# A change to a kernel

A Trainium2 kernel in raw Bass. Each change is traced through the code before it is run; then its result is given, and at the end why.

## The inputs

From the reference program:

~~~python
D_MODEL = 1024
BATCH = 1
SEQ = 512
DEPTH = 2
GRID_W = 64
CTX_LEN = 256
N_MOD = 9
D_FF = 2816
RMS_EPS = 1e-6
A_HEADS = 8
A_KV_HEADS = 2
A_HEAD_DIM = 64
WINDOW = 128
BLOCK = WINDOW
ROPE_BASE = 10000.0
B_HEADS = 4
B_DK = 64
B_DV = 128
B_GATE_RANK = 16
B_GATE_NORM = 16.0
B_CHUNK = 64
POOL_WINDOWS = (2, 4, 8, 16)
POOL_GROUP = D_MODEL // len(POOL_WINDOWS)
A_Q = A_HEADS * A_HEAD_DIM
A_KV = A_KV_HEADS * A_HEAD_DIM
B_QK = B_HEADS * B_DK
B_V = B_HEADS * B_DV
PROJ_SIZES = (A_Q, A_KV, A_KV, B_QK, B_QK, B_V, B_V, 2 * B_GATE_RANK)
PROJ_DIM = A_Q + 2 * A_KV + 2 * B_QK + 2 * B_V + 2 * B_GATE_RANK
MIX_OUT = A_Q + B_V
DEPTH_2 = 1
M_HEADS = 4
M_V_DIM = 128
M_QK_DIM = 64
M_CHUNK = 64
WINDOWS = (128, 512, 2048)
DILATIONS = (1, 4, 16)
ROT_DIM = A_HEAD_DIM // 4
ROPE_THETA = 500000.0
MIX_WIDTH = M_HEADS * M_V_DIM + A_HEADS * A_HEAD_DIM
IN_COLS = sum(IN_SPLITS)
HALF_STEP = 0.5
EPS = 1e-6
NEG_INF = -1e30
_drawn_inputs = setup_inputs
def setup_inputs(seed=0):
    out = dict(first_inputs(seed))
    for name, value in second_inputs(seed + 1).items():
        if name != "x":
            out[name + "_2"] = value
    return out
def setup_inputs(seed=0):
    import zlib
    import numpy as np
    out = dict(_drawn_inputs(seed))
    spreads = {}
    factors = {'b_mod': 3.782,
     'w_a2_f': 4.567,
     'b_a_f': 8.0,
     'w_a2_b': 3.524,
     'b_a_b': 8.0,
     'sink': 8.0,
     'gla_g': 7.691,
     'b_ada_2': 2.859,
     'g_ffn1_2': 8.0,
     'g_mix_2': 8.0,
     'g_q_2': 8.0,
     'g_k_2': 8.0,
     'g_mh_2': 64.0,
     'g_ffn2_2': 23.354,
     'g_final_2': 8.437}
    for name, (base, spread) in spreads.items():
        noise = np.random.default_rng([zlib.crc32(name.encode()), seed]).standard_normal(out[name].shape)
        drawn = base * np.exp(spread * noise) if base else spread * noise
        out[name] = jnp.asarray(drawn.astype(out[name].dtype))
    for name, factor in factors.items():
        out[name] = (out[name] * factor).astype(out[name].dtype)
    return out
~~~

## The kernel

This version passes the check below. Parts that the changes do not touch are left out, as marked.

~~~python
from collections import namedtuple
from contextlib import ExitStack
import numpy as np
import concourse.bass as bass
from concourse import mybir
F32 = mybir.dt.float32
F32R = mybir.dt.float32r
BF16 = mybir.dt.bfloat16
I32 = mybir.dt.int32
ALU = mybir.AluOpType
ACT = mybir.ActivationFunctionType
AXX = mybir.AxisListType.X
D = 1024
T = 512
# ... lines 15 to 19 left out
NUNIT = 5
# ... lines 21 to 32 left out
AQ, AK, AV, GQ, GK, GV, GR, GZ = 0, 4, 5, 6, 8, 10, 14, 18
MQ, MK, MV, MO, MG, DQ, DK, DV = 0, 2, 4, 8, 12, 13, 17, 21
NIN2 = 25
Tok = namedtuple("Tok", "sem value")
NONE = Tok(None, 0)
class Sig:
    def __init__(self, sem):
        self.sem, self.n = sem, 0
    def next(self, by=1):
        self.n += by
        return Tok(self.sem, self.n)
class Eng:
    def __init__(self, e):
        self.e, self.passed = e, {}
    def wait_ge(self, sem, value):
        if value > self.passed.get(id(sem), 0):
            self.e.wait_ge(sem, value)
            self.passed[id(sem)] = value
class Step:
    def tensor(self, pe):
        pass
    def scalar(self, act):
        pass
    def vector(self, dve):
        pass
# ... lines 58 to 67 left out
        self.landed = P.raw[self.slot].next(16)
        self.before, P.inslot[self.slot] = P.inslot[self.slot], self
        self.users = []
class Lent:
    def __init__(self, users):
        self.users = users
class LoadStep(Step):
    def __init__(self, ld):
        self.ld = ld
# ... lines 77 to 83 left out
    def __init__(self, P, name, view, src, by_act):
        self.view, self.src, self.by_act = view, src, by_act
        self.landed = P.s[name].next(16)
# ... lines 87 to 89 left out
    def scalar(self, act):
        if self.by_act:
            act.e.dma_start(self.view, self.src).then_inc(self.landed.sem, 16)
class Unit:
    def __init__(self, P, ld, ring):
        at = ring.places[ring.n % len(ring.places)]
        ring.n += 1
        self.ld = ld
        self.hi, self.lo = ring.WH[:, at, :], ring.WL[:, at, :]
        self.before, ring.at[at] = ring.at.get(at), self
        self.hi_done, self.lo_done = P.s["w_hi"].next(), P.s["w_lo"].next()
        ld.users = [self.hi_done, self.lo_done]
        self.used = NONE
class Ring:
    def __init__(self, WH, WL, places):
        self.WH, self.WL, self.places, self.n, self.at = WH, WL, list(places), 0, {}
    def shrink(self, n):
        size = len(self.places)
        order = [self.places[(self.n - 2 + i) % size] for i in range(size)]
# ... lines 109 to 111 left out
    def __init__(self, P, src, ring, loaded=None):
        self.load = None if loaded else LoadStep(Load(P, src))
        self.u = Unit(P, loaded or self.load.ld, ring)
# ... lines 115 to 123 left out
    def vector(self, dve):
        u = self.u
        dve.wait_ge(*u.hi_done)
        dve.e.tensor_tensor(u.lo, u.ld.view, u.hi.bitcast(F32), ALU.subtract).then_inc(u.lo_done.sem, 1)
def dense(pe, out, u, ws, x, wide, first, last, done=NONE):
# ... lines 129 to 140 left out
        self.P = P
        for _ in range(3):
            self.landed = P.s["const"].next(16)
        P.consts = self.landed
        self.silu = [P.s["cond"].next() for _ in range(3)]
        P.cond = self.silu[-1]
    def sync(self, sp):
        P = self.P
# ... lines 149 to 151 left out
    def tensor(self, pe):
        pe.wait_ge(*self.landed)
    def vector(self, dve):
        dve.wait_ge(*self.landed)
    def gpsimd(self, pool):
        pool.wait_ge(*self.landed)
    def scalar(self, act):
        act.wait_ge(*self.landed)
        for i, n in enumerate(("c", "c_ctx", "c_2")):
            act.e.activation(self.P.SC[:, :, i], self.P.vec(n, 0, 8), ACT.Silu).then_inc(self.silu[i].sem, 1)
class Diag(Step):
    def __init__(self, P, cond, dst):
        self.P, self.cond, self.dst = P, cond, dst
        self.done = P.s["sp_diag"].next()
    def vector(self, dve):
        P = self.P
# ... lines 168 to 172 left out
    def __init__(self, P, diag, half, bank, after=()):
        self.P, self.diag, self.bank, self.after = P, diag, bank, after
        self.dst = diag.dst[:, half * 512:(half + 1) * 512]
        self.summed, self.done = P.s["sp_mm"].next(), P.s["sp_out"].next()
    def tensor(self, pe):
        P = self.P
# ... lines 179 to 181 left out
        pe.e.matmul(P.banks[self.bank], P.ONE, self.dst, start=True, stop=True).then_inc(self.summed.sem, 1)
    def scalar(self, act):
        act.wait_ge(*self.summed)
        act.e.activation(self.dst, self.P.banks[self.bank], ACT.Copy).then_inc(self.done.sem, 1)
class ModRow:
    def __init__(self, P, blk, row):
        self.P, self.blk, self.row = P, blk, row
# ... lines 189 to 192 left out
    def __init__(self, r, f):
        r.ld[f] = Load(r.P, r.src[f])
        super().__init__(r.ld[f])
class ModDot(Step):
    def __init__(self, P, row, f, view, landed, conds):
        self.P, self.row, self.f, self.view, self.landed, self.conds = P, row, f, view, landed, conds
        self.free = P.dotfree[row % 2]
        self.before = P.dotted
        self.spread = [P.spread, P.spread_x]
        self.dump = P.DUMP[:, :]
        self.done = [P.s["mod_dot"].next() for _ in conds]
        P.dotted = self.done[-1]
# ... lines 205 to 215 left out
    def __init__(self, P, k, view, landed, nf):
        self.P, self.k, self.view, self.landed, self.nf = P, k, view, landed, nf
        self.done = P.s["mod_mm"].next()
    def tensor(self, pe):
        P, k = self.P, self.k
# ... lines 221 to 226 left out
class ModDone(Step):
    def __init__(self, P, blk, row, nc, done, nf=0, mul=NONE):
        self.P, self.blk, self.row, self.done, self.nf, self.mul = P, blk, row, done, nf, mul
        self.third, self.jj = row // 3, row % 3
        self.i = 3 * blk + self.third
        self.sums, self.ders = [], []
        for _ in range(nc):
# ... lines 234 to 238 left out
        P.modt[self.i, self.jj] = self.ders[-1] or self.sums[-1]
    def vector(self, dve):
        P, jj, third, blk, row = self.P, self.jj, self.third, self.blk, self.row
        bias = P.vec("b_mod" if blk < 2 else "b_ada_2", (blk if blk < 2 else 0) * 72 + 8 * row, 8)
# ... lines 243 to 245 left out
        for j in range(len(self.sums)):
            nf = self.nf
            M, R = P.MOD[:, self.i, j, 8 * jj:8 * jj + 8], P.DER[:, self.i, :, 8 * j:8 * j + 8]
# ... lines 249 to 262 left out
    def __init__(self, P):
        self.P, self.before = P, P.rooted
        P.rooted = self.done = P.s["root"].next()
    def scalar(self, act):
        P = self.P
        act.wait_ge(*self.before)
        act.e.activation(P.ROOT[:, 0:1], P.EPSC[0:6, :], ACT.Sqrt).then_inc(self.done.sem, 1)
class Sums:
    def __init__(self, P, w):
        self.P, self.w = P, w
        self.sq, self.add, self.free, self.ready = {}, {}, {}, {}
    def plan(self, k, ready):
        P = self.P
        self.free[k] = P.safree if k == 0 else P.sqfree[k % 2]
# ... lines 277 to 283 left out
    def square(self, act, k):
        P, w = self.P, self.w
        act.wait_ge(*self.ready[k])
        act.wait_ge(*self.free[k])
        dst = P.SA[:, 0:w] if k == 0 else P.SQ[:, k % 2, 0:w]
        act.e.activation(dst, P.XT[:, k, 0:w], ACT.Square).then_inc(self.sq[k].sem, 1)
        if k == 7:
            self.root.scalar(act)
    def late(self, dve, k):
# ... lines 293 to 297 left out
class SumX(Step):
    def __init__(self, P, k, landed):
        self.P, self.k, self.landed = P, k, landed
        self.free = P.xadd[k - 2] if k > 2 else (P.xadd[0] if k else NONE)
        self.sq = P.s["sum_sq"].next()
        self.last = P.xadd[k - 1] if k else NONE
        P.xadd[k] = P.s["x_add"].next() if k else self.sq
        P.sat = P.xadd[k]
        if k:
            P.sqfree[k % 2] = P.xadd[k]
    def scalar(self, act):
        P, k = self.P, self.k
# ... lines 310 to 312 left out
        act.e.activation(P.SQ[:, k % 2, :] if k else P.SA[:, :], P.XT[:, k, :], ACT.Square).then_inc(self.sq.sem, 1)
    def gpsimd(self, pool):
        P, k = self.P, self.k
        if k:
            pool.wait_ge(*self.sq)
            pool.wait_ge(*self.last)
            pool.e.tensor_tensor(P.SA[:, :], P.SA[:, :], P.SQ[:, k % 2, :], ALU.add).then_inc(P.xadd[k].sem, 1)
class Newton:
    def __init__(self, P, ss_ready):
        self.ready = ss_ready
        self.v, self.root = P.s["rs_dve"].next(), P.s["rs_act"].next()
        self.inv, self.half, self.prod, self.done = (P.s["rs_dve"].next() for _ in range(4))
    def scalar(self, act, R, V):
        act.wait_ge(*self.v)
        act.e.activation(R, V, ACT.Sqrt).then_inc(self.root.sem, 1)
    def vector(self, dve, R, V, ss, width):
# ... lines 329 to 335 left out
        dve.e.tensor_tensor(V, V, R, ALU.mult).then_inc(self.prod.sem, 1)
        dve.wait_ge(*self.prod)
        dve.e.scalar_tensor_tensor(R, V, 1.5, R, ALU.add, ALU.mult).then_inc(self.done.sem, 1)
class RstdSum(Step):
    def __init__(self, P, nq):
        self.P, self.nq = P, nq
# ... lines 342 to 344 left out
        P.factor = self.newton.done
    def tensor(self, pe):
        P = self.P
        out = P.banks[7][0:6, 256:384]
        pe.wait_ge(*self.sat)
        for q in range(self.nq):
            m = pe.e.matmul(out, P.Z11[:, 5 - q:11 - q], P.SA[:, q * 128:(q + 1) * 128], start=q == 0, stop=True,
                            skip_group_check=q > 0)
        m.then_inc(self.summed.sem, 1)
    def scalar(self, act):
        self.newton.scalar(act, self.P.R6[:, 0:128], self.P.R6[:, 128:256])
    def vector(self, dve):
        P = self.P
        self.newton.vector(dve, P.R6[:, 0:128], P.R6[:, 128:256], P.banks[7][0:6, 256:384], 1024)
class RstdSpread(Step):
    def __init__(self, P, nq):
        self.P, self.nq, self.ready, self.free = P, nq, P.factor, P.downfree
        P.rstd = self.done = P.s["rs_row"].next()
    def tensor(self, pe):
        P = self.P
# ... lines 365 to 367 left out
            m = pe.e.matmul(P.banks[4 + q // 4][:, (q % 4) * 128:(q % 4) * 128 + 128], P.SEL6[:, q, :],
                            P.R6[:, 0:128], start=True, stop=True)
        m.then_inc(self.done.sem, 1)
class H:
    def __init__(self, HH, HL, HC):
        self.HH, self.HL, self.HC = HH, HL, HC
        self.hi, self.lo = {}, {}
    def x(self, k, c0):
        return (self.HH[:, k, :], self.HL[:, k, :]) if c0 == 0 else self.HC[:, k, :]
    def wait(self, pe, k, c0):
# ... lines 378 to 387 stand in the diff
            c0 = segs[at[0]][0]
            h.hi[at[1], c0], h.lo[at[1], c0] = P.s["n_hi"].next(), P.s["n_lo"].next()
            self.free[at] = P.sqfree[at[1] % 2]
            P.sqfree[at[1] % 2] = h.lo[at[1], c0]
        P.downfree = self.scaled[self.order[-1]]
    def parts(self, n, k):
        c0, c1, j = self.segs[n]
        h = self.h
        hh, hl = (h.HH[:, k, :], h.HL[:, k, :]) if c0 == 0 else (h.HC[:, k, 0:TC], h.HC[:, k, TC:2 * TC])
        return c0, c1, j, self.P.SQ[:, k % 2, 0:c1 - c0], hh, hl
    def scalar(self, act):
        for t in self.after:
            act.wait_ge(*t)
        for n, k in self.order:
            c0, c1, j, t_, hh, hl = self.parts(n, k)
            act.wait_ge(*self.scaled[n, k])
            act.e.activation(hh, t_, ACT.Identity, bias=self.P.mod_b(self.mi, k, j)).then_inc(self.h.hi[k, c0].sem, 1)
    def vector(self, dve):
        P, h = self.P, self.h
        def low(n, k):
            c0, c1, j, t_, hh, hl = self.parts(n, k)
            dve.wait_ge(*h.hi[k, c0])
            dve.e.scalar_tensor_tensor(hl, t_, P.mod_b(self.mi, k, j), hh.bitcast(F32),
                                       ALU.add, ALU.subtract).then_inc(h.lo[k, c0].sem, 1)
        for t in self.after:
            dve.wait_ge(*t)
        dve.wait_ge(*self.rstd)
        dve.wait_ge(*P.modt[self.mi, 0])
        dve.wait_ge(*P.modt[self.mi, 1])
        for i, (n, k) in enumerate(self.order):
            c0, c1, j, t_, hh, hl = self.parts(n, k)
# ... lines 419 to 424 left out
class FinalNorm(Step):
    def __init__(self, P, gname, sums):
        self.P, self.gname, self.sums, self.rstd = P, gname, sums, P.rstd
        self.done = []
# ... lines 429 to 434 left out
        P.downfree = self.done[-1]
    def scalar(self, act):
        if self.sums:
            for k in range(8):
                self.sums.square(act, k)
    def vector(self, dve):
        P = self.P
        dve.wait_ge(*self.rstd)
# ... lines 443 to 448 left out
    def sync(self, sp):
        if not self.sums:
            for k in range(8):
                sp.wait_ge(*self.done[k])
                sp.e.dma_start(self.P.a["out"][:, k, :], self.P.XT[:, k, 0:T]).then_inc(self.P.stored.sem, 16)
# ... lines 454 to 456 left out
        self.P, self.mi, self.segs, self.h = P, mi, segs, h
# ... lines 458 to 460 left out
        sb = lambda n, s, dt: P.sb(ctx, P.name(n), s, dt)
        self.GH, self.GL = sb("GH", [128, self.NG, T], F32R), sb("GL", [128, self.NG, T], F32R)
        self.GC = sb("GC", [128, self.NG, 2 * TC], F32R) if two else None
        self.S = sb("S", [128, 2, self.w], F32)
# ... lines 465 to 473 left out
class Up(Step):
    def __init__(self, F, c, units):
        P = self.P = F.P
        self.F, self.c, self.units = F, c, units
        ns = len(F.segs)
        self.bank, self.free, self.done = {}, {}, {}
# ... lines 480 to 484 left out
        order = [(q, n) for n in range(ns) for q in range(2)] if c == 0 else [(q, n) for q in range(2) for n in range(ns)]
        for at in order:
# ... lines 487 to 489 left out
        self.copy, self.add, self.silu, self.mul, self.hi, self.lo, self.sfree, self.sxfree = ({} for _ in range(8))
# ... lines 491 to 512 left out
    def tensor(self, pe):
        F, P = self.F, self.P
# ... lines 515 to 534 left out
    def tiles(self, n):
        F, c = self.F, self.c
        c0, c1, j = F.segs[n]
# ... lines 538 to 542 left out
        F, P, c = self.F, self.P, self.c
# ... lines 544 to 562 left out
    def vector(self, dve):
        F, P = self.F, self.P
# ... lines 565 to 581 left out
class Down(Step):
    def __init__(self, F, fs, units, sums=None):
        P = self.P = F.P
        self.F, self.fs, self.units, self.sums = F, fs, units, sums
        self.bank, self.free, self.done, self.evac = {}, {}, {}, {}
# ... lines 587 to 601 left out
        P.downfree = F.dfree[b]
    def tensor(self, pe):
        F, P, fs = self.F, self.P, self.fs
# ... lines 605 to 615 left out
    def scalar(self, act):
        if self.sums:
            for d in range(8):
                self.sums.square(act, d)
    def vector(self, dve):
        F, P = self.F, self.P
# ... lines 622 to 633 left out
class Proj:
    def __init__(self, P, h, banks, side):
        self.P, self.h, self.banks, self.side = P, h, banks, side
        self.free = {b: NONE for b in banks}
# ... lines 638 to 640 left out
    def bank(self):
# ... lines 642 to 649 left out
        self.ch, self.u, self.c0, self.c1 = ch, unit, c0, c1
        self.b = pr.bank()
        self.free = pr.free[self.b]
        self.out = pr.P.banks[self.b]
        self.done = None
# ... lines 655 to 658 left out
        self.order = [(p, k) for p in parts for k in range(8)] if one else [
            (p, k) for at in (0, T) for k in range(8) for p in parts if p.c0 == at]
# ... lines 661 to 672 left out
class Evac(Step):
    def __init__(self, pr, p, dst, f, after=(), scale=1.0, bias=None, rows=None, XS=None):
        P = pr.P
        self.P, self.p, self.dst, self.f, self.after, self.scale, self.bias, self.rows = P, p, dst, f, after, scale, bias, rows
        self.ctx = p.c0 > 0
# ... lines 678 to 684 left out
        self.done = P.s["p_out"].next(self.n)
# ... lines 686 to 689 left out
    def scalar(self, act):
# ... lines 691 to 700 left out
        if self.n > 1:
            for g, dst in enumerate(self.dst):
                act.e.activation(dst, src[64 * g:64 * g + 36, :], self.f, bias=self.bias[g]).then_inc(self.done.sem, 1)
# ... lines 704 to 706 left out
    def vector(self, dve):
        if self.ctx:
            p = self.p
            dve.wait_ge(*p.done)
            dve.wait_ge(*self.copied)
# ... lines 712 to 714 left out
        P = self.P = pr.P
        self.x, self.ready, self.PR, self.RT, self.TMP, self.tables = x, ready, PR, RT, TMP, tables
        self.b, self.free = pr.sidebank()
        self.turned = P.s["side_mm"].next()
        self.sin, self.cos = P.s["rope"].next(), P.s["rope"].next()
        self.before = P.ropedone
        P.ropedone = self.done = P.s["rope"].next()
# ... lines 722 to 726 left out
        pe.e.matmul(self.P.banks[self.b], self.PR, self.x, start=True, stop=True).then_inc(self.turned.sem, 1)
# ... lines 728 to 736 left out
class Turn(Step):
    def __init__(self, pr, src, n, dst, ready, slot):
        P = self.P = pr.P
        self.src, self.n, self.dst, self.ready = src, n, dst, ready
        self.b, self.free = pr.sidebank()
        self.turned = P.vbfree[slot] = P.s["side_mm"].next()
        self.done = pr.sidefree[self.b] = P.s["turn"].next()
# ... lines 744 to 750 left out
    def vector(self, dve):
        dve.wait_ge(*self.turned)
        dve.e.tensor_copy(self.dst, self.P.banks[self.b][:, 0:self.n * 128].rearrange("p (n f) -> p n f", f=128)).then_inc(self.done.sem, 1)
class HiLo(Step):
    def __init__(self, P, x, hi, lo, ready, after=()):
        self.x, self.hi, self.lo, self.ready, self.after = x, hi, lo, ready, after
        self.hi_done, self.done = P.s["x_hi"].next(), P.s["x_lo"].next()
    def scalar(self, act):
        for t in list(self.ready) + list(self.after):
            act.wait_ge(*t)
        act.e.activation(self.hi, self.x, ACT.Copy).then_inc(self.hi_done.sem, 1)
    def vector(self, dve):
        dve.wait_ge(*self.hi_done)
        dve.e.tensor_tensor(self.lo, self.x, self.hi.bitcast(F32), ALU.subtract).then_inc(self.done.sem, 1)
class PoolLoad(Step):
    def __init__(self, P, name, pairs, after=()):
        self.pairs, self.after = pairs, after
        for _ in pairs:
            self.landed = P.s[name].next(16)
# ... lines 770 to 774 left out
class CopyTable(Step):
    def __init__(self, P, dst, src, landed):
        self.dst, self.src, self.landed = dst, src, landed
        self.done = P.s["table"].next()
    def scalar(self, act):
        act.wait_ge(*self.landed)
        act.e.activation(self.dst, self.src, ACT.Copy).then_inc(self.done.sem, 1)
class Mix:
    def __init__(self, MIX, MH, ML):
        self.MIX, self.MH, self.ML = MIX, MH, ML
        self.hi, self.lo, self.order = {}, {}, []
class MixSplit(Step):
# ... lines 787 to 791 left out
    def scalar(self, act):
# ... lines 793 to 795 left out
        for k in self.ks:
            act.e.activation(mix.MH[:, k, :], mix.MIX[:, k, :], ACT.Copy).then_inc(mix.hi[k].sem, 1)
    def vector(self, dve):
        mix = self.mix
        for k in self.ks:
            dve.wait_ge(*mix.hi[k])
            dve.e.tensor_tensor(mix.ML[:, k, :], mix.MIX[:, k, :], mix.MH[:, k, :].bitcast(F32),
                                ALU.subtract).then_inc(mix.lo[k].sem, 1)
class OutMM(Step):
# ... lines 805 to 812 left out
    def tensor(self, pe):
# ... lines 814 to 817 left out
        for i, k in enumerate(ms.order):
            pe.wait_ge(*ms.hi[k])
            pe.wait_ge(*ms.lo[k])
            dense(pe, self.P.banks[self.b], u, slice(k * 128, (k + 1) * 128), (ms.MH[:, k, :], ms.ML[:, k, :]), True,
                  i == 0, i == 7, self.done)
    def scalar(self, act):
        self.sums.square(act, self.d)
    def vector(self, dve):
        P = self.P
        x = P.XT[:, self.d, 0:T]
        dve.wait_ge(*self.done)
# ... lines 829 to 912 stand in the diff
        self.k, self.b = 2 * grp.g + o, grp.bank[o]
        self.evac = bfree[self.b] = P.s["out_add"].next()
        sums.plan(self.k, self.evac)
    def scalar(self, act):
        self.sums.square(act, self.k)
    def vector(self, dve):
        P = self.P
        x = P.XT[:, self.k, 0:T]
        dve.wait_ge(*self.grp.done[self.o])
        dve.wait_ge(*P.modt[self.mi, 2])
        dve.e.scalar_tensor_tensor(x, P.banks[self.b], P.mod_g(self.mi, self.k), x, ALU.mult, ALU.add).then_inc(self.evac.sem, 1)
        self.sums.late(dve, self.k)
# ... lines 925 to 938 left out
class WinSink(Step):
# ... lines 940 to 945 left out
    def tensor(self, pe):
        pe.wait_ge(*self.diag)
        P = self.w.P
        pe.e.matmul(P.banks[6][:, 0:8], P.ONE[0:8, :], self.w.SD, start=True, stop=True).then_inc(self.spread.sem, 1)
    def vector(self, dve):
# ... lines 951 to 954 left out
        dve.e.tensor_copy(w.SK.rearrange("p (j par) -> p par j", par=2),
                          P.banks[6][:, 0:8].rearrange("p (par j) -> p par j", par=2)).then_inc(self.copied.sem, 1)
        dve.wait_ge(*self.copied)
        dve.e.tensor_scalar(w.NSK, w.SK, -1.0, None, ALU.mult).then_inc(self.done.sem, 1)
class WinScore(Step):
# ... lines 960 to 972 left out
    def view(self, par):
        bl = Window.blocks(self.n)
        nk = 128 * len(bl)
        wide = self.w.P.wide[par]
        return bl, nk, wide, wide[:, 512 - nk:768]
    def tensor(self, pe):
# ... lines 979 to 983 left out
        def product(Q, K, first):
            for par in range(2):
                bl, nk, wide, view = self.view(par)
# ... lines 987 to 989 left out
            for par in range(2):
                wide, r = w.P.wide[par], slice(64 * par, 64 * par + 64)
# ... lines 992 to 995 left out
        for par in range(2):
            bl, nk, wide, view = self.view(par)
            for o, m, there in ((512 - nk, 0, n > 0), (384, 1, n < 3)):
                if there:
                    pe.e.matmul(wide[:, o:o + 128], w.IDB, w.ML[:, m * 128:(m + 1) * 128], start=False, stop=True,
                                skip_group_check=True)
# ... lines 1002 to 1015 left out
    def scalar(self, act):
        w, s = self.w, self.n % 2
        for par in range(2):
            hs = 2 * self.j + par
            bl, nk, wide, view = self.view(par)
# ... lines 1021 to 1072 left out
class WinPV(Step):
# ... lines 1074 to 1080 left out
    def tensor(self, pe):
# ... lines 1082 to 1088 left out
        for i, b in enumerate(bl):
            for par in range(2):
                r = slice(64 * par, 64 * par + 64)
                m = pe.e.matmul(P.banks[6][r, j * 128:(j + 1) * 128], w.VA[:, b, r],
                                w.PT[:, self.q % 2, par, i * 128:(i + 1) * 128], start=i == 0, stop=i == len(bl) - 1,
                                skip_group_check=True)
# ... lines 1095 to 1106 left out
    def scalar(self, act):
        w, s = self.w, self.n % 2
        act.wait_ge(*self.sink)
        act.e.activation(w.ES[:, s, :], w.ES[:, s, :], ACT.Exp).then_inc(self.sinkexp.sem, 1)
# ... lines 1111 to 1179 left out
    def __init__(self, g, after):
        self.g, self.after = g, after
        self.t = [g.P.s["gla_z"].next() for _ in range(4)]
        g.masks, g.zeros = self.t[1], self.t[3]
# ... lines 1184 to 1231 left out
    def __init__(self, g, d):
        self.g, self.d, self.gate = g, d, g.gate[d]
        self.ln, self.done = g.P.s["gla_act"].next(), g.P.s["gla_dve"].next()
        g.logs[d] = self
    def scalar(self, act):
        g = self.g
        act.wait_ge(*self.gate.exp)
        act.e.activation(g.GA[:, :, :], g.GA[:, :, :], ACT.Ln, bias=1.0).then_inc(self.ln.sem, 1)
# ... lines 1240 to 1246 left out
    def __init__(self, g, d, p):
        self.g, self.d, self.p, self.ready = g, d, p, g.logs[d].done
        self.done = g.P.s["gla_dve"].next()
        g.scan[d, p] = self
# ... lines 1251 to 1272 left out
    def __init__(self, g, d):
        self.g, self.d, self.q = g, d, g.exps[d]
        self.done = self.q.tq = g.P.s["gla_dve"].next()
    def vector(self, dve):
        g = self.g
        dve.wait_ge(*self.q.exp)
        dve.e.scalar_tensor_tensor(g.QT[:, self.d, :, :], g.GQt[:, :, :], 0.125, g.E, ALU.mult, ALU.mult).then_inc(self.done.sem, 1)
class GlaK(Step):
    def __init__(self, g, d):
        self.g, self.d, self.q = g, d, g.exps[d]
        self.exp = self.q.kexp = g.P.s["gla_act"].next()
    def scalar(self, act):
        g = self.g
        act.wait_ge(*self.q.tq)
        act.e.activation(g.E, g.GN[self.d][:, :, 0:T], ACT.Exp, scale=0.0625).then_inc(self.exp.sem, 1)
class GlaKMul(Step):
    def __init__(self, g, d):
        self.g, self.d, self.q = g, d, g.exps[d]
        self.done = self.q.tk = g.P.s["gla_dve"].next()
    def vector(self, dve):
        g = self.g
        dve.wait_ge(*self.q.kexp)
        dve.e.tensor_tensor(g.KT[:, self.d, :, :], g.GKt[:, :, 0:T], g.E, ALU.mult).then_inc(self.done.sem, 1)
class GlaDec(Step):
    def __init__(self, g, d):
        self.g, self.d = g, d
        self.done = g.P.s["gla_act"].next()
        g.dec = self.done
# ... lines 1301 to 1322 left out
    def __init__(self, g, d):
        self.g, self.d, self.ready = g, d, g.ended[d]
        self.done = g.endexp[d] = g.P.s["gla_act"].next()
    def scalar(self, act):
        x = self.g.KE[self.d][:, :, :]
        act.wait_ge(*self.ready)
        act.e.activation(x, x, ACT.Exp, scale=0.0625).then_inc(self.done.sem, 1)
class GlaKE(Step):
    def __init__(self, g, d):
        self.g, self.d, self.ready = g, d, g.endexp[d]
        self.done = g.kedone[d] = g.P.s["gla_dve"].next()
# ... lines 1334 to 1489 left out
    def __init__(self, g):
        self.g = g
        self.newton = Newton(g.P, g.outs[3].sum)
        g.factor = self.newton.done
    def scalar(self, act):
        self.newton.scalar(act, self.g.R, self.g.V)
    def vector(self, dve):
        self.newton.vector(dve, self.g.R, self.g.V, self.g.SS, 128)
# ... lines 1498 to 1581 left out
    def __init__(self, SQ, RS, TM, RT, PR, landed, gained):
        self.SQ, self.RS, self.TM, self.RT, self.PR, self.landed, self.gained = SQ, RS, TM, RT, PR, landed, gained
        self.sqfree = self.rsfree = self.tmpfree = NONE
class QGain(Step):
    def __init__(self, P, GQ8, after):
        self.P, self.GQ8, self.after = P, GQ8, after
        self.done = P.s["rope"].next()
    def vector(self, dve):
        for t in self.after:
            dve.wait_ge(*t)
        dve.e.tensor_scalar(self.GQ8, self.P.vec("g_q_2"), 0.125, None, ALU.mult).then_inc(self.done.sem, 1)
# ... lines 1593 to 1645 left out
    def __init__(self, m, ready):
        self.m, self.ready = m, ready
        self.t = [m.P.s["ml_act"].next() for _ in range(3)]
        m.gates = self.t[2]
# ... lines 1650 to 1662 left out
    def __init__(self, m):
        self.m = m
        self.t = [m.P.s["ml_dve"].next() for _ in range(4)]
        m.u = self.t[3]
# ... lines 1667 to 1678 left out
    def __init__(self, m):
        self.m = m
        self.t = [m.P.s["ml_dve"].next() for _ in range(3)]
        m.max = self.t[2]
# ... lines 1683 to 1691 left out
    def __init__(self, m):
        self.m = m
        m.em = m.P.s["ml_act"].next()
    def scalar(self, act):
        m = self.m
        act.wait_ge(*m.max)
        act.e.activation(m.EM, m.EM, ACT.Exp, scale=-1.0).then_inc(m.em.sem, 1)
# ... lines 1699 to 1712 left out
    def vector(self, dve):
        m = self.m
        dve.wait_ge(*self.turned)
        dve.e.tensor_copy(m.UT, m.P.banks[self.b][:, 0:144].rearrange("p (s h) -> p s h", h=36)).then_inc(self.copied.sem, 1)
# ... lines 1717 to 2144 left out
    def __init__(self, after):
        self.after = list(after)
    def tensor(self, pe):
        for t in self.after:
            pe.wait_ge(*t)
    def scalar(self, act):
        for t in self.after:
            act.wait_ge(*t)
    def vector(self, dve):
        for t in self.after:
            dve.wait_ge(*t)
# ... lines 2156 to 2159 left out
    def __init__(self, nc, ctx):
        super().__init__()
        self.nc, self.ctx = nc, ctx
# ... lines 2163 to 2165 left out
class Program:
    def __init__(self, nc, ctx, a):
# ... lines 2168 to 2191 left out
        WL = self.sb(ctx, "WL", [128, NUNIT, 1024], F32R)
# ... lines 2193 to 2205 left out
    def sb(self, ctx, name, shape, dt):
        self.address[name] = -(-self.nc.sbuf_base // 32) * 32
        return ctx.enter_context(self.nc.sbuf_tensor(name, shape, dt))
    def over_ring(self, name, shape, dt, offset):
        return self.nc.alloc_sbuf_tensor_at(self.name(name), shape, dt, offset=self.ring_at + offset)
    def at(self, name, shape, dt, address):
        return self.nc.alloc_sbuf_tensor_at(self.name(name), shape, dt, offset=address)
    def name(self, s):
        return f"{s}_{self.stage}"
# ... lines 2215 to 2217 left out
    def mod_a(self, i, k, j=0):
        return self.DER[:, i, 0, 8 * j + k:8 * j + k + 1]
    def mod_b(self, i, k, j=0):
        return self.MOD[:, i, j, k:k + 1]
    def mod_g(self, i, k, j=0):
        return self.DER[:, i, 2, 8 * j + k:8 * j + k + 1]
    def add(self, step):
        self.steps.append(step)
        return step
# ... lines 2227 to 2229 left out
    def split(self, srcs):
# ... lines 2231 to 2243 left out
    def stage_of(self, jobs, following):
        main = [j for j in jobs if isinstance(j[0], list)]
        units, self.units = self.units or self.split(main[0][0]), None
        at = 0
# ... lines 2248 to 2266 left out
    def start(self, units):
        a, nf = self.a, 6
        with ExitStack() as ctx:
# ... lines 2270 to 2277 left out
            def load_dot(i, by_act):
                at = feats[i]
# ... lines 2280 to 2292 left out
            mul = lambda k: self.add(ModMul(self, k, *muls[k], nf)).done
# ... lines 2294 to 2314 left out
    def rstd_of(self, nq):
        self.add(RstdSum(self, nq))
        self.add(RstdSpread(self, nq))
    def norm_tiles(self, ctx, two):
        sb = lambda n, s: self.sb(ctx, self.name(n), s, F32R)
        return H(sb("HH", [128, 8, T]), sb("HL", [128, 8, T]), sb("HC", [128, 8, 2 * TC]) if two else None)
# ... lines 2321 to 2326 left out
    def ffn(self, mi, segs, wi, wo, after, following, blk=None, rows=(), early=()):
        with self.scope() as ctx:
# ... lines 2329 to 2331 left out
            F = Ffn(self, ctx, mi, segs, self.norm_split(ctx, mi, segs, after, ready=bool(early)))
# ... lines 2333 to 2397 left out
    def out_products(self, mi, w, mix, bfree, following):
        sums = Sums(self, T)
        def job(d):
            def run(units):
                self.over = self.add(OutMM(self, mi, mix, d, units[0], bfree, sums)).done
            return ([w[d]], run)
        self.stage_of([job(d) for d in range(8)], following)
    def side_by_side(self, *parts, extra=0):
        parts, n = list(parts), 0
        while parts:
            n += 1
            parts = [g for g in parts if next(g, "end") != "end"]
# ... lines 2410 to 2439 stand in the diff
        with self.scope() as outer:
            sb = lambda n, s, dt=F32: self.sb(outer, self.name(n), s, dt)
            MIX = sb("MIX", [128, 8, T])
            QA, GRt = MIX[:, 0:4, :], MIX[:, 4:8, :]
            KA, VA = sb("KA", [128, W]), sb("VA", [128, 6, 128])
            GQt, GKt = sb("GQt", [128, 2, T]), sb("GKt", [128, 2, W])
            rounded = lambda n, shape, over: self.at(n, shape, F32R, self.address[over])
            KH, KL = rounded("KH", [128, W], "SA"), rounded("KL", [128, W], self.name("KA"))
            QL, ML = rounded("QL", [128, 4, T], self.name("MIX")), rounded("ML", [128, 8, T], self.name("MIX"))
# ... lines 2449 to 2456 left out
            with ExitStack() as ctx:
# ... lines 2458 to 2484 left out
                def evac(p):
                    ch, c0, c1 = p.ch, p.c0, p.c1
# ... lines 2487 to 2515 left out
                order = [GZ, AV, AK] + list(range(GK, GR)) + [0, 1, 2, 3] + list(range(GR, GZ)) + [GQ, GQ + 1]
# ... lines 2517 to 2525 left out
            QH = self.at("QH", [128, 4, T], F32R, low)
# ... lines 2527 to 2544 left out
    def window(self, w, QA):
# ... lines 2546 to 2549 left out
        last = len(w.pairs)
# ... lines 2551 to 2620 left out
    def mixer_hybrid(self, mi, after, following):
        a = self.a
        with self.scope() as outer:
            sb = lambda n, s, dt=F32: self.sb(outer, self.name(n), s, dt)
            rounded = lambda n, shape, address: self.at(n, shape, F32R, address)
            at = lambda n: self.address[n] if n in self.address else self.address[self.name(n)]
# ... lines 2627 to 2632 left out
            QH, KH = (rounded(n, [128, 4, T], at("RAW") + (2 + 2 * i) * 4096) for i, n in enumerate(("QH", "KH")))
            QL, KL = rounded("QL", [128, 4, T], at("MIX") + 8192), rounded("KL", [128, 4, T], at("DKt"))
# ... lines 2635 to 2638 left out
            with ExitStack() as ctx:
# ... lines 2640 to 2675 left out
                def evac(p):
# ... lines 2677 to 2686 left out
                    elif ch == MG:
                        o = VOFF["gate_bias_2"]
                        self.follow(lag, gates(out([G[0:36, g, :] for g in range(2)], ACT.Identity, after=after,
                                                   bias=[self.VT[0:36, o + g:o + g + 1] for g in range(2)])))
# ... lines 2691 to 2698 left out
                order = [DQ, DV, MG, DV + 1, DQ + 1, DV + 2, DV + 3, DQ + 2, MQ, MQ + 1, DQ + 3, MK, MK + 1]
# ... lines 2700 to 2717 left out
    def mlstm(self, m, w, mix, w_out):
# ... lines 2719 to 2733 left out
        last = self.add(MlSum(m, before))
# ... lines 2735 to 2762 left out
        for h in range(5):
            yield
            if factor:
                last = self.add(MlOut(m, factor)).done
# ... lines 2767 to 2772 left out
    def dilated(self, w):
        last = len(w.pairs)
# ... lines 2775 to 2844 left out
def cols(w):
    k, n = w.shape
    return np.ascontiguousarray(w.reshape(k // 128, 128, n // 128, 128).transpose(2, 1, 0, 3)).reshape(n // 128, 128, k)
def feat(v):
    return np.ascontiguousarray(v.reshape(-1, 128).T)
def halves(x):
    w = np.ascontiguousarray(x.astype(np.float32)).view(np.uint32)
    return np.ascontiguousarray((w >> 16).astype(np.uint16)).view(np.float32)
def constants():
    k = {}
    one = np.ones((128, 128), np.float32)
    idn = np.eye(128, dtype=np.float32)
    z = np.zeros((128, 12), np.float32)
    z[:, 5], z[:, 11] = 1.0, EPS
# ... lines 2859 to 2869 stand in the diff
    y = np.arange(896)[None, :] - 384 - i
    near = [(np.abs(y) % d == 0) & (np.abs(y) // d <= 64) for d in (1, 4, 16)]
    count = near[0].astype(np.float32) + near[1] + near[2]
    add = np.where(count > 0, 0.0, -BIG)
    k["cb"] = np.concatenate([idn, left, right], axis=1).astype(np.float32)
    k["dil"] = halves(np.concatenate([idn, add, count], axis=1))
    pos = np.arange(T)
    f = np.float32(10000.0) ** (-np.arange(16, dtype=np.float32) / np.float32(16))
    ang = [(pos // 64).astype(np.float32)[:, None] * f, (pos % 64).astype(np.float32)[:, None] * f]
    head = np.concatenate([np.concatenate([t_, t_], axis=1) for t_ in ang], axis=1).T
    ang = np.concatenate([head, head], axis=0)
    k["rope1"] = np.ascontiguousarray(np.stack([np.cos(ang), np.sin(ang)], axis=1).astype(np.float32))
# ... lines 2882 to 2983 left out
~~~

## The check

Each version is built for the chip and then run in the instruction-level simulator with its race detector on. The run must end, and the outputs must be finite and agree with the reference within bounds. A version can fail by a data race, a semaphore race, a deadlock, NaN or inf, wrong values, a read of memory that it has not written, or a refusal by the build. The simulator fills memory that was never written with NaN and refuses most reads of bytes that still belong to an earlier tile. The race detector takes semaphore waits and drains, with what follows from them, as order. Queue order serves between TensorE's matmuls and transposes, except in the row-tile case below; on another engine it does not order a compute instruction's write after an earlier compute instruction's read, whatever the distance. It also counts as data races, when nothing orders them, two engines on one PSUM bank and 32-partition quadrant, reads included; two matmuls from different row tiles of one tiling mode into one bank and quadrant; and two Pool instructions in which different Q7 cores both read or both write the same 16 partitions, the cores being counted from each operand's start partition. A wait on an engine's compute instruction covers its earlier compute instructions. Most reads of SBUF or PSUM bytes last written under another tensor's name are refused, padding included.

## Change 1, to the kernel above

~~~diff
--- before.py
+++ after.py
@@ -378,10 +378,10 @@
         pe.wait_ge(*self.hi[k, c0])
         pe.wait_ge(*self.lo[k, c0])
 class NormSplit(Step):
-    def __init__(self, P, mi, segs, h, after):
+    def __init__(self, P, mi, segs, h, after, ks=range(8)):
         self.P, self.mi, self.segs, self.h, self.after = P, mi, segs, h, after
         self.rstd = P.rstd
-        self.order = [(n, k) for n in range(len(segs)) for k in range(8)]
+        self.order = [(n, k) for n in range(len(segs)) for k in ks]
         self.free, self.scaled = {}, {}
         for at in self.order:
             self.scaled[at] = P.s["n_mul"].next()
@@ -829,84 +829,48 @@
         dve.wait_ge(*P.modt[self.mi, 2])
         dve.e.scalar_tensor_tensor(x, P.banks[self.b], P.mod_g(self.mi, self.d), x, ALU.mult, ALU.add).then_inc(self.evac.sem, 1)
         self.sums.late(dve, self.d)
-class PoolH(Step):
-    def __init__(self, P, mi, H, TT, PAD, after):
-        self.P, self.mi, self.H, self.TT, self.PAD, self.after = P, mi, H, TT, PAD, after
-        self.rstd = P.rstd
-        self.zero = [P.s["pool_z"].next() for _ in range(2)]
-        self.mul = [P.s["n_mul"].next() for _ in range(8)]
-        self.h = [P.s["n_hi"].next() for _ in range(8)]
-        P.downfree = self.mul[-1]
-    def scalar(self, act):
-        for t in self.after:
-            act.wait_ge(*t)
-        for k in range(8):
-            act.wait_ge(*self.mul[k])
-            act.e.activation(self.H[:, k, self.PAD:self.PAD + T], self.TT[:, k % 2, :], ACT.Identity,
-                             bias=self.P.mod_b(self.mi, k)).then_inc(self.h[k].sem, 1)
-    def vector(self, dve):
-        P = self.P
-        for t in self.after:
-            dve.wait_ge(*t)
-        dve.e.memset(self.H[:, :, 0:self.PAD], 0.0).then_inc(self.zero[0].sem, 1)
-        dve.e.memset(self.H[:, :, self.PAD + T:2 * self.PAD + T], 0.0).then_inc(self.zero[1].sem, 1)
-        dve.wait_ge(*self.rstd)
-        dve.wait_ge(*P.modt[self.mi, 0])
-        dve.wait_ge(*P.modt[self.mi, 1])
-        for k in range(8):
-            if k > 1:
-                dve.wait_ge(*self.h[k - 2])
-            dve.e.scalar_tensor_tensor(self.TT[:, k % 2, :], P.XT[:, k, 0:T], P.mod_a(self.mi, k), P.banks[4][:, 0:T],
-                                       ALU.mult, ALU.mult).then_inc(self.mul[k].sem, 1)
-class PoolGroup(Step):
-    def __init__(self, P, ph, g, tiles, landed, plfree, bfree):
-        self.P, self.ph, self.g, self.tiles, self.landed = P, ph, g, tiles, landed
-        self.n = 3 + min(g, 3)
-        self.t = [P.s["pool_dve"].next() for _ in range(self.n)]
-        self.plfree = plfree.get(g - 2, NONE)
-        self.bank = [2 * (g % 2) + o for o in range(2)]
+class PoolProd(Step):
+    def __init__(self, P, h, g, WH, WL, split, zfree):
+        self.P, self.h, self.g, self.WH, self.WL, self.split = P, h, g, WH, WL, split
+        self.free = zfree.get(g - 2, NONE)
+        self.out = P.wide[g % 2]
+        self.done = P.s["group"].next()
+    def tensor(self, pe):
+        h, g = self.h, self.g
+        pe.wait_ge(*self.free)
+        pe.wait_ge(*self.split.done)
+        for b in range(4):
+            t, out = slice(b * 128, b * 128 + 128), self.out[:, b * 256:b * 256 + 256]
+            for i in range(2):
+                k = 2 * g + i
+                h.wait(pe, k, 0)
+                pe.e.matmul(out, h.HH[:, k, t], self.WH[:, g, i, :], start=i == 0, stop=False)
+                pe.e.matmul(out, h.HL[:, k, t], self.WH[:, g, i, :], start=False, stop=False)
+                m = pe.e.matmul(out, h.HH[:, k, t], self.WL[:, g, i, :], start=False, stop=i == 1)
+        m.then_inc(self.done.sem, 1)
+class PoolMean(Step):
+    def __init__(self, P, prod, Z, M, landed, zfree, ztile, bfree):
+        self.P, self.prod, self.g, self.Z, self.M, self.landed = P, prod, prod.g, Z, M, landed
+        self.zused = ztile.get(self.g - 2, NONE)
+        self.copied = zfree[self.g] = P.s["pool_act"].next()
+        self.bank = [5 + (2 * self.g + o) % 3 for o in range(2)]
         self.free = [bfree.get(b, NONE) for b in self.bank]
         self.done = [P.s["group"].next() for _ in range(2)]
-        plfree[g] = self.done[1]
-    def tensor(self, pe):
-        P, PL, WP = self.P, self.tiles["PL"], self.tiles["WP"]
-        pe.wait_ge(*self.t[-1])
+        ztile[self.g] = self.done[1]
+    def scalar(self, act):
+        act.wait_ge(*self.prod.done)
+        act.wait_ge(*self.zused)
+        act.e.activation(self.Z[:, self.g % 2, :], self.prod.out[:, :], ACT.Copy).then_inc(self.copied.sem, 1)
+    def tensor(self, pe):
+        pe.wait_ge(*self.copied)
         pe.wait_ge(*self.landed)
         for o in range(2):
             pe.wait_ge(*self.free[o])
-            for i in range(2):
-                m = pe.e.matmul(P.banks[self.bank[o]], WP[:, self.g, i, o * 128:(o + 1) * 128], PL[:, self.g % 2, i, :],
-                                start=i == 0, stop=i == 1)
+            for b in range(4):
+                lo, hi = max(0, 128 * b - 8), min(T, 128 * b + 136)
+                m = pe.e.matmul(self.P.banks[self.bank[o]][:, lo:hi], self.Z[:, self.g % 2, b * 256 + o * 128:b * 256 + o * 128 + 128],
+                                self.M[:, self.g, b, 0:hi - lo], start=b == 0, stop=True, skip_group_check=b > 0)
             m.then_inc(self.done[o].sem, 1)
-    def vector(self, dve):
-        g, ph, t = self.g, self.ph, self.t
-        P2, P4, P8, PL, CNT = (self.tiles[n] for n in ("P2", "P4", "P8", "PL", "CNT"))
-        PAD = ph.PAD
-        w = T + 2 * PAD
-        h = lambda lo, hi: ph.H[:, 2 * g:2 * g + 2, lo:hi]
-        for x in (ph.h[2 * g], ph.h[2 * g + 1], ph.zero[0], ph.zero[1]):
-            dve.wait_ge(*x)
-        dve.e.tensor_tensor(P2[:, :, 1:w], h(0, w - 1), h(1, w), ALU.add).then_inc(t[0].sem, 1)
-        S, i = P2, 1
-        if g >= 1:
-            dve.wait_ge(*t[0])
-            dve.e.tensor_tensor(P4[:, :, 2:w - 1], P2[:, :, 1:w - 2], P2[:, :, 3:w], ALU.add).then_inc(t[1].sem, 1)
-            S, i = P4, 2
-        if g >= 2:
-            dve.wait_ge(*t[1])
-            dve.e.tensor_tensor(P8[:, :, 4:w - 3], P4[:, :, 2:w - 5], P4[:, :, 6:w - 1], ALU.add).then_inc(t[2].sem, 1)
-            S, i = P8, 3
-        if g >= 3:
-            dve.wait_ge(*t[2])
-            dve.e.tensor_tensor(P2[:, :, 8:8 + T], P8[:, :, 4:4 + T], P8[:, :, 12:12 + T], ALU.add).then_inc(t[3].sem, 1)
-            S, i = P2, 4
-        p = PL[:, g % 2, :, :]
-        dve.wait_ge(*t[i - 1])
-        dve.wait_ge(*self.landed)
-        dve.wait_ge(*self.plfree)
-        dve.e.tensor_tensor(p, S[:, :, PAD:PAD + T], CNT[:, g:g + 1, :].broadcast_to([128, 2, T]), ALU.mult).then_inc(t[i].sem, 1)
-        dve.wait_ge(*t[i])
-        dve.e.tensor_tensor(p, p, h(PAD, PAD + T), ALU.subtract).then_inc(t[i + 1].sem, 1)
 class PoolAdd(Step):
     def __init__(self, P, mi, grp, o, bfree, sums):
         self.P, self.mi, self.grp, self.o, self.sums = P, mi, grp, o, sums
@@ -2410,30 +2374,39 @@
             if extra and n % extra == 0 and len(parts) == 2:
                 next(parts[-1], None)
     def mixer_pool(self, mi, after, following):
-        PAD = 8
-        w = T + 2 * PAD
         a = self.a
         with self.scope() as ctx:
+            sb = lambda n, s: self.sb(ctx, self.name(n), s, F32)
+            WP, M, Z = sb("WP", [128, 4, 2, 256]), sb("BAND", [128, 4, 4, 144]), sb("Z", [128, 2, 1024])
+            WPH = self.sb(ctx, self.name("WPH"), [128, 4, 2, 256], F32R)
+            WPL = self.at("WPL", [128, 4, 2, 256], F32R, self.address[self.name("WP")])
+            weights = self.add(PoolLoad(self, "pool_w", [(WP[:, :, :, :], a["pool_w"])], after)).landed
+            band = self.add(PoolLoad(self, "pool_in", [(M[:, :, :, :], a["pool_band"])], after)).landed
+            h = self.norm_tiles(ctx, False)
+            self.rstd_of(T // 128)
+            split = self.add(HiLo(self, WP[:, :, :, :], WPH[:, :, :, :], WPL[:, :, :, :], [weights]))
+            sums = Sums(self, T)
+            zfree, ztile, bfree, prods, means = {}, {}, {}, {}, {}
+            def prod(g):
+                self.add(NormSplit(self, mi, [(0, T, 0)], h, after, (2 * g, 2 * g + 1)))
+                prods[g] = self.add(PoolProd(self, h, g, WPH, WPL, split, zfree))
+            def mean(g):
+                means[g] = self.add(PoolMean(self, prods[g], Z, M, band, zfree, ztile, bfree))
+            def add(g):
+                return [self.add(PoolAdd(self, mi, means[g], o, bfree, sums)) for o in range(2)][1]
+            prod(0)
+            prod(1)
+            mean(0)
+            prod(2)
+            mean(1)
+            prod(3)
+            add(0)
+            mean(2)
+            add(1)
+            mean(3)
             self.units = self.split(following)
-            sb = lambda n, s: self.sb(ctx, self.name(n), s, F32)
-            hp = sb("H", [128, 8, w])
-            tiles = {n: sb(n, [128, 2, w]) for n in ("P2", "P4", "P8")}
-            tiles["PL"], tiles["CNT"], tiles["WP"] = sb("PL", [128, 2, 2, T]), sb("CNT", [128, 4, T]), sb("WP", [128, 4, 2, 256])
-            load = self.add(PoolLoad(self, "pool_in", [(tiles["CNT"][:, :, :], a["pool_cnt"]),
-                                                       (tiles["WP"][:, :, :, :], a["pool_w"])], after))
-            TT = sb("TN", [128, 2, T])
-            self.rstd_of(T // 128)
-            ph = self.add(PoolH(self, mi, hp, TT, PAD, after))
-            sums = Sums(self, T)
-            plfree, bfree, late = {}, {}, []
-            for g in range(4):
-                grp = self.add(PoolGroup(self, ph, g, tiles, load.landed, plfree, bfree))
-                for x in late:
-                    for o in range(2):
-                        self.add(PoolAdd(self, mi, x, o, bfree, sums))
-                late = [grp]
-            for o in range(2):
-                last = self.add(PoolAdd(self, mi, grp, o, bfree, sums))
+            add(2)
+            last = add(3)
         return [last.evac]
     def mixer_ab(self, mi, after, following):
         a = self.a
@@ -2859,11 +2832,14 @@
     k["sel6"] = np.ascontiguousarray(np.broadcast_to(np.eye(6, dtype=np.float32)[:, :, None], (6, 6, 128)))
     k["consts"] = np.concatenate([one, idn, z], axis=1)
     t = np.arange(T)
-    cnt = []
-    for w in (2, 4, 8, 16):
+    band = np.zeros((128, 4, 4, 144), np.float32)
+    for g, w in enumerate((2, 4, 8, 16)):
         lo, hi = np.maximum(t - w // 2, 0), np.minimum(t + (w - w // 2), T)
-        cnt.append(1.0 / (hi - lo))
-    k["pool_cnt"] = np.ascontiguousarray(np.broadcast_to(np.array(cnt, np.float32)[None], (128, 4, T)))
+        m = ((t[:, None] >= lo) & (t[:, None] < hi)) * (1.0 / (hi - lo)) - np.eye(T)
+        for n in range(4):
+            c0, c1 = max(0, 128 * n - 8), min(T, 128 * n + 136)
+            band[:, g, n, 0:c1 - c0] = m[128 * n:128 * n + 128, c0:c1]
+    k["pool_band"] = band
     i, j = np.arange(128)[:, None], np.arange(128)[None, :]
     left = np.where(j >= i, 0.0, -BIG)
     right = np.where(j <= i, 0.0, -BIG)
~~~

### Trace

1. The hunks, in order.
   - `NormSplit` gains `ks=range(8)`, and `self.order` runs over `ks`. It touches SQ slots `k % 2`, bank 4 and `P.downfree`.
   - `PoolH` and `PoolGroup` are removed. `PoolProd` (PE, `P.wide[g % 2]`, semaphore `group`) and `PoolMean` (ACT copy into Z, semaphore `pool_act`; PE into banks `5 + (2 * self.g + o) % 3`) are added.
   - `mixer_pool` has new tiles BAND, Z, WPH, WPL (at WP's address) and HH/HL, and a new order of steps.
   - `constants` replaces `pool_cnt` with `pool_band` [128, 4, 4, 144].

2. `NormSplit` with two chunks per call. For g = 0 the order is (0,0), (0,1); for g = 3 it is (0,6), (0,7).
   - SQ reuse goes through `self.free[at] = P.sqfree[at[1] % 2]`, followed by `P.sqfree[...] = h.lo[...]`. Chunk 2 therefore gets chunk 0's low-part token even across calls.
   - `P.downfree = self.scaled[self.order[-1]]` ends at chunk 7's multiply, the last read of bank 4.
   - The lines that wait on `free` (419 to 424) are left out, but the bookkeeping is unbroken by the split into calls.

3. Is the weight split in place safe? `HiLo` runs the ACT copy WP to WPH after `weights`. DVE then waits `hi_done` and writes WPL = WP - WPH over the same bytes, element by element. PE waits `split.done`, the DVE token, and DVE has itself waited for the ACT one. WPL is written in full under its own name, 4·2·256 elements, before PE reads it. This closes at `pe.wait_ge(*self.split.done)`.

4. `PoolProd` accumulation. For b = 0 the output is columns 0:256, with six matmuls over i = 0, 1, `start` on the first only and `stop` on the sixth. b = 1 takes 256:512 in the same 2 KiB bank, and its `start` clears the bank's bits, as the Trainium skill's PSUM page states. Does that damage b = 0? No: its six matmuls are already issued and nothing is added to it later. b = 2 and b = 3 repeat this in the next bank. The definition of `wide` is left out; `Window` uses at least 768 columns of it.

5. Reuse of `wide`. `prod(2)` is built after `mean(0)`, which set `zfree[0]`, so `zfree.get(0)` is a real token. `prod(3)` follows `mean(1)` and gets `zfree[1]`. The PE write of wide[0] for g = 2 therefore waits for the ACT copy of g = 0.

6. Z slots. `mean(2)` takes `ztile.get(0)`, the `done[1]` of `mean(0)`, and ACT waits it before overwriting slot 0. PE waits `copied` before reading. Closed by `act.wait_ge(*self.zused)`.

7. Arithmetic of the band. `m[t, s]` is 1/(hi-lo) where source t lies in s's window, minus the identity. For w = 16, source t reaches outputs t-7 to t+8, so block n needs 128n-7 to 128n+135. The slice `128n-8 : 128n+136` covers it, with at most 144 columns. For b = 0, columns 0:136 are written with `start`. For b = 1, columns 120:264 add on 120:136, where bits are set, and overwrite elsewhere, where bits are clear. The last is 376:512. Values are right if the bank is left alone.

8. Banks of `PoolMean`, by hand from `5 + (2 * g + o) % 3`:
   - g = 0: 5, 6.
   - g = 1: 7, 5.
   - g = 2: 6, 7.
   - g = 3: 5, 6.

   Four groups of two outputs rotate over three banks, so g = 1, o = 1 already reuses bank 5.

9. Who frees bank 5 for `mean(1)`? The constructor takes `self.free = [bfree.get(b, NONE) for b in self.bank]`. `bfree` is filled only by `PoolAdd`: `self.evac = bfree[self.b] = P.s["out_add"].next()`. The build order is `prod(0)`, `prod(1)`, `mean(0)`, `prod(2)`, `mean(1)`, `prod(3)`, `add(0)`. At `mean(1)` no `PoolAdd` exists, so `bfree` is empty and both entries are NONE. The line `pe.wait_ge(*self.free[o])` with value 0 emits nothing, because `if value > self.passed.get(...)` fails.

10. Does some other wait order it? Before writing bank 5 for g = 1, PE waits `copied` of g = 1 (ACT) and `landed`. That ACT copy waits `prod.done` of g = 1 and an empty `zused`. PE's preceding `prod(2)` waits chunks 4 and 5 of `NormSplit`. None of these depends on `add(0)`: on DVE, `add(0)` stands after the `NormSplit` of chunks 6 and 7, so every DVE token PE has waited on is earlier than that read.

11. The collision, then. `PoolAdd` of g = 0, o = 0 reads `P.banks[5]` on DVE after `self.grp.done[0]`, while PE's `mean(1)`, o = 1, writes all of bank 5 with nothing between them. In the other direction DVE waits only for group 0's token. The read and write of the same bytes are unordered. PE will probably overwrite the group 0 result before DVE reads it, so values would be wrong as well.

12. The later ones. `mean(2)` comes after `add(0)` and before `add(1)`. Its bank 6 has `add(0)`'s token, but bank 7 still gives NONE while `add(1)`, o = 0, must read bank 7. `mean(3)` comes after `add(1)`: bank 5 has a token, but for bank 6 it holds `add(0)`'s, although `mean(2)`'s result there awaits `add(2)`. Three unprotected reuses in all.

13. Other places, briefly.
   - Old use of banks 5 to 7: bank 7's Newton read precedes `rstd`, which every normalized chunk follows.
   - XT writes in `PoolAdd` follow the scaled reads through ACT's high parts, which DVE waits on.
   - Tiles come to about 65 KiB against about 57 KiB before, a small growth.
   - Deadlock: PE waits too little rather than too much, and each engine's order follows the build order with no cycle seen.
   - Operands are legal: PE reads SBUF, ACT reads PSUM, and Pool touches none of the new PSUM views.

14. Weighing. The missing wait on bank 5 is fixed by the build order and holds on every schedule. It is an unordered PE write against a DVE read, which the race detector should report ahead of any comparison of values. The forecast is a data race on bank 5 between `mean(1)` and `add(0)`.

Verdict before the run: it fails with a data race (chance of passing: 3 in 100).

### Result

The version failed with a data race.

~~~text
PsumBankConflict: PSUM bank conflict (core 0): PE WRITE(ps2) and the earlier DVE READ(ps2) both use PSUM bank 5, partitions 0-31, and nothing orders them: the earlier instruction is DVE instruction #1393 and engine PE is only synchronized with DVE instructions through #1388.
Prior Instruction I-24308 : DVE TensorScalarPtr wait:S[s_group]>=471 out=[dt.float32@XT_set:[[6144, 128], [1, 512]]] in=[dt.float32@ps2_set+512:[[1024, 128], [1, 512]], dt.float32@DER_set+224:[[432, 128], [1, 1]], dt.float32@XT_set:[[6144, 128], [1, 512]]] op0=AluOpType.mult reverse0=False op1=AluOpType.add reverse1=False apply_transpose=False is_tensor_scalar_addr=False is_scalar_tensor_tensor=True is_tensor_tensor_scan=False negate_second_output=False  update:S[s_out_add]++1
Current Instruction I-10822 :  PE Matmult out=[dt.float32@ps2_set+512:[[1024, 128], [1, 136]]] in=[dt.float32@BAND_6_set+576:[[2304, 128], [1, 136]], dt.float32@Z_6_set+1152:[[2048, 128], [1, 128]]] start_tensor_calc=True stop_tensor_calc=True tile_size=(128, 128) tile_position=(0, 0) 
~~~

## Trying a fix

Steps 9 to 12 found it. PE instruction I-10822 is `mean(1)`, o = 1, b = 0, on bank 5; DVE instruction I-24308, #1393, is `add(0)`'s read. PE is ordered only through #1388. Every `mean(g)` after the first must be built after `add(g - 1)`.

~~~diff
--- before.py
+++ after.py
@@ -2388,6 +2388,7 @@
             sums = Sums(self, T)
             zfree, ztile, bfree, prods, means = {}, {}, {}, {}, {}
+            for g in range(4):
+                self.add(NormSplit(self, mi, [(0, T, 0)], h, after, (2 * g, 2 * g + 1)))
             def prod(g):
-                self.add(NormSplit(self, mi, [(0, T, 0)], h, after, (2 * g, 2 * g + 1)))
                 prods[g] = self.add(PoolProd(self, h, g, WPH, WPL, split, zfree))
             def mean(g):
@@ -2399,12 +2400,12 @@
             mean(0)
             prod(2)
+            add(0)
             mean(1)
             prod(3)
-            add(0)
+            add(1)
             mean(2)
-            add(1)
+            add(2)
             mean(3)
             self.units = self.split(following)
-            add(2)
             last = add(3)
         return [last.evac]
~~~

All three bank reuses now find their `out_add` tokens, while `zfree` still protects both wide areas. Building every `NormSplit` first keeps the sums' claims on SQ after all normalization claims. No tile is added. Each wait points to an earlier-built step, so no cycle appears. The remaining risk is the left-out bodies of `Sums` and `NormSplit`, or a later fault in the band values or the next stage that the first stop hid. Chance of passing: 85 in 100.

The patched version passed the check.

The run confirms the patch under the check; it was not run on a chip. It cures the fault, since each reusing `mean` now waits for the evacuation of its banks. "All three bank reuses" is a miscount: there are five, three of them unprotected. It gives up an overlap: on ACT every Z copy now follows all the normalization work. No run tested moving `NormSplit` or the build order alone.

## Why change 1 failed

`PoolMean` looks up the release of its banks in `bfree` when it is constructed, and only `PoolAdd` fills that table. An add built later therefore gives no token, or leaves an older user's token in place.

Before the change, `PoolGroup` used banks `2 * (g % 2) + o`, and the adds of group g - 2 were built before group g, so the lookup found the right token.

A chip would be exposed too: by the Trainium skill's page on PSUM, a TensorE write and a VectorE read on one bank and quadrant at once raise an error and return wrong data. Whether they overlap there was not run.

The trace in hindsight. The forecast was right, and steps 8 to 11 decided it. Step 11 errs in "PE will probably overwrite the group 0 result before DVE reads it": the message gives the DVE READ as the earlier instruction, so in this run the read came first. Step 10's claim that PE's DVE tokens are all older is borne out by #1388 against #1393. The three unprotected reuses of step 12 recount correctly; for banks 7 and 6 no run shows them, and the patched version has none, since each mean there follows the add that frees its bank. The tile sums of step 13 recount to 65 and 56.9 KiB. Step 2 leaned on left-out lines for the SQ waits.

To carry over. When steps take their "bank free" token from a table at construction, list for each bank reuse whether the step that stores that token is built earlier; a later one yields no wait at all, or an older user's token.
